# A change to a kernel

A Trainium2 kernel in Tile. Each change is traced through the code before it is run; then its result is given, and at the end why.

## The inputs

From the reference program:

~~~python
D_MODEL = 1024
BATCH = 1
SEQ = 256
DEPTH = 2
N_MIXERS = 2
N_CONV_LAYERS = (DEPTH + 1) // 2
N_ATTN_LAYERS = DEPTH // 2
D_FF = 2816
CONV_WIDTH = 31
N_HEADS = 16
HEAD_DIM = D_MODEL // N_HEADS
D_ATTN = N_HEADS * HEAD_DIM
BLOCK_Q = 128
RMS_EPS = 1e-6
LN_EPS = 1e-5
_first_inputs = first_inputs
_narrow_inputs = first_inputs
DEPTH_2 = 1
MLA_HEADS = 8
MLA_NOPE = 128
MLA_ROPE = 64
MLA_V = 128
Q_LORA = 384
KV_LORA = 256
MOBA_HEADS = 8
MOBA_HD = 128
MOBA_BLOCK = 256
MOBA_TOPK = 3
MOBA_QCHUNK = 32
Q_BLOCK = 128
CONV_W = 3
ROPE_THETA = 10000.0
EPS = 1e-6
NEG = -1e30
N_BRANCH = 2
OFF_QLAT = 0
OFF_KVLAT = OFF_QLAT + Q_LORA
OFF_KPE = OFF_KVLAT + KV_LORA
OFF_MOBA = OFF_KPE + MLA_ROPE
OFF_GATE = OFF_MOBA + 3 * MOBA_HEADS * MOBA_HD
IN_COLS = OFF_GATE + N_BRANCH * D_MODEL
F32 = jnp.float32
DEPTH_3 = 1
ATT_HEADS = 8
ATT_HEAD_DIM = 64
ATT_QK_WIDTH = ATT_HEADS * 2 * ATT_HEAD_DIM
ATT_V_WIDTH = ATT_HEADS * 2 * ATT_HEAD_DIM
SSD_EXPAND = 2
SSD_HEAD_DIM = 64
def setup_inputs(seed=0):
    out = dict(first_inputs(seed))
    for name, value in second_inputs(seed + 1).items():
        if name != "x":
            out[name + "_2"] = value
    for name, value in third_inputs(seed + 2).items():
        if name != "x":
            out[name + "_3"] = value
    return out
def setup_inputs(seed=0):
    import zlib
    import numpy as np
    out = dict(_drawn_inputs(seed))
    spreads = {}
    factors = {'attn_norm_2': 8.0,
     'b_gate_2': 8.0,
     'q_norm_2': 8.0,
     'w_uq_2': 8.0,
     'kv_norm_2': 8.0,
     'w_o_mla_2': 2.685,
     'w_o_moba_2': 2.929,
     'ffn_norm_2': 8.0,
     'conv_b_2': 8.0,
     'conv_b_3': 3.359,
     'ssd_norm_w_3': 3.728,
     'lambda_q1_3': 3.079,
     'lambda_k1_3': 3.336,
     'lambda_q2_3': 3.204,
     'lambda_k2_3': 5.418,
     'subln_w_3': 8.0,
     'norm_ffn_w_3': 2.777,
     'b_group_router_3': 5.216,
     'b_expert_router_3': 8.0,
     'final_norm_w_3': 2.75}
    for name, (base, spread) in spreads.items():
        noise = np.random.default_rng([zlib.crc32(name.encode()), seed]).standard_normal(out[name].shape)
        drawn = base * np.exp(spread * noise) if base else spread * noise
        out[name] = jnp.asarray(drawn.astype(out[name].dtype))
    for name, factor in factors.items():
        out[name] = (out[name] * factor).astype(out[name].dtype)
    return out
~~~

## The kernel

This version passes the check below. Parts that the changes do not touch are left out, as marked.

~~~python
# ... lines 1 to 6 stand in the diff
from concourse import mybir
from concourse.bass import ds
F = mybir.dt.float32
R32 = mybir.dt.float32r
I32 = mybir.dt.int32
AF = mybir.ActivationFunctionType
OP = mybir.AluOpType
AX = mybir.AxisListType
ET = mybir.EngineType
PSUM = bass.MemoryType.PSUM
P = 128
T = 256
# ... lines 19 to 25 stand in the diff
SUB = 1024
UNITS = 24
NT = 10
NA = 7
NPE = (8, 10, 12, 12, 14, 14, 18, 28)
HF = 2
LAG3 = 0
LATE = 4
WHOLE = ("up2", "wo1", "pw2", "bssd", "in2b", "omla", "out2")
NUB = 4
WV = (2, 6, 9, 11, 13)
LAGS = 1
# ... lines 38 to 43 stand in the diff
    pieces, c = [], 0
    if kp < kc:
        for c in range(0, len(sizes), 2):
            for k in range(0, kc, kp):
                pieces += [(c, c + 1, k, k + kp), (c + 1, c + 2, k, k + kp)]
        return pieces
    for n in sizes:
        pieces.append((c, c + n, 0, kc))
        c += n
    return pieces
def _pack_lin(w, cols, sizes, kp):
# ... lines 55 to 57 left out
    for c0, c1, k0, k1 in pieces:
        idx = np.concatenate(cols[c0:c1])
        blk = w[k0 * P:k1 * P][:, idx].reshape(k1 - k0, P, c1 - c0, P)
        parts.append(blk.transpose(1, 2, 0, 3).reshape(-1))
# ... lines 62 to 75 left out
def _plan():
# ... lines 77 to 84 left out
    sq = dict(kc=8, cols=_chunks(8), sizes=k8(8), kp=8)
# ... lines 86 to 120 left out
PCOLS = {}
def _param_cols(i=None):
    spec = []
    def add(name, n, f=None):
# ... lines 125 to 193 left out
RC = {}
# ... lines 195 to 207 left out
        RC[n] = (off, a.shape[1])
        off += a.shape[1]
    return np.ascontiguousarray(np.concatenate([a for _, a in parts], 1).astype(np.float32))
def prepare(i):
# ... lines 212 to 258 left out
    wr = np.concatenate([i["w_group_router_3"][0], i["w_expert_router_3"][0]], 1)
# ... lines 260 to 265 left out
ALL = ("b1_0_ffn0", "b1_0_mix", "b1_0_ffn1", "b1_1_ffn0", "b1_1_mix", "b1_1_ffn1",
       "b2_attn", "b2_ffn", "b3_mix", "moe")
def run(gen):
    for _ in gen:
        pass
def weave(n, first, second, fill, per, lag=1):
    got = []
    for i in range(n + lag):
        if i < n:
            got.append(first(i))
        if i >= lag:
            second(i - lag, got[i - lag])
        for _ in range(per):
            next(fill, None)
def newton(nc, v, y, t):
    nc.vector.tensor_scalar(out=y.bitcast(I32), in0=v.bitcast(I32), scalar1=1, scalar2=None,
                            op0=OP.logical_shift_right)
    nc.vector.tensor_scalar(out=y.bitcast(I32), in0=y.bitcast(I32), scalar1=-1.0, scalar2=1597463007.0,
                            op0=OP.mult, op1=OP.add)
    for _ in range(3):
        nc.vector.tensor_tensor(out=t, in0=y, in1=y, op=OP.mult)
        nc.vector.scalar_tensor_tensor(out=t, in0=t, scalar=-0.5, in1=v, op0=OP.mult, op1=OP.mult)
        nc.vector.scalar_tensor_tensor(out=y, in0=t, scalar=1.5, in1=y, op0=OP.add, op1=OP.mult)
# ... lines 289 to 294 stand in the diff
    def nm(self, s):
        self.n += 1
        return f"{s}_{self.n}"
    def tl(self, pool, shape, tag, dt=F, bufs=None):
        kw = {} if bufs is None else dict(bufs=bufs)
        return pool.tile(shape, dt, tag=tag, name=self.nm(tag), **kw)
    def chunks(self, n):
        us = [self.tl(self.up, [P, 4, T], "u") for _ in range((n + 3) // 4)]
        return [us[c // 4][:, c % 4] for c in range(n)]
    def tokens(self):
        return [self.tl(self.up, [P, D], "u") for _ in range(2)]
    def sm(self, tag, shape=(P, T), bufs=None, dt=F):
        return self.tl(self.sp, list(shape), tag, dt, bufs)
    def pa(self):
        return self.tl(self.pp, [P, 512], "pa", bufs=NPA)
    def pl(self):
        return self.tl(self.pp, [P, 512], "pl", bufs=8 - NPA)
    def col(self, name, j=0, n=1):
        o = PCOLS[name][0] + j
        return self.pc[:, o:o + n]
    def cst(self, name, a=0, b=None):
        o, n = CC[name]
        return _const(self.cc, self.cz, o + a, o + (n if b is None else b))
    def load_split(self, dram, off, blocks, width=P):
        nc = self.nc
        L = blocks * width
        raw = self.tl(self.wp, [P, SLOT], "raw", bufs=3)
# ... lines 322 to 324 left out
        tiles = []
        for a in range(0, blocks, per):
            n = min(per, blocks - a) * width
            wh = self.tl(self.wp, [P, SUB], "wh", R32)
            wl = self.tl(self.wp, [P, SUB], "wl", R32)
            src = raw[:, a * width:a * width + n]
            nc.scalar.activation(wh[:, :n], src, AF.Copy)
            nc.vector.tensor_tensor(out=wl[:, :n], in0=src, in1=wh[:, :n].bitcast(F), op=OP.subtract)
            tiles.append((wh, wl))
        def get(i):
            wh, wl = tiles[i // per]
# ... lines 336 to 342 stand in the diff
        pack = name not in WHOLE
        off = 0
        todo = []
        for c0, c1, k0, k1 in _lin_pieces(kc, s["sizes"], s["kp"]):
            n = (c1 - c0) * (k1 - k0)
            if c0 >= c_from and (c_to is None or c0 < c_to):
                todo.append((c0, c1, k0, k1, off))
# ... lines 350 to 353 left out
        def load():
            if len(got) < len(todo):
                c0, c1, k0, k1, off = todo[len(got)]
                got.append(self.load_split(self.ap["w_" + name], off, (c1 - c0) * (k1 - k0)))
                self.unhook()
        def mm(c, k, get, c0, k0, k1):
            wh, wl = get((c - c0) * (k1 - k0) + k - k0)
            x = xk(k)
            if one:
                st = k == 0 and not (pack and (c - c_from) % 2)
                nc.tensor.matmul(ps[c], lhsT=wh, rhs=x[:, :T], start=st, stop=False, skip_group_check=True)
# ... lines 365 to 377 left out
        if wide:
            for _ in range(wide):
                load()
            head, todo = todo[:wide], todo[wide:]
# ... lines 382 to 387 left out
            for c0, c1, *_ in head:
                epi([(c, ps.pop(c)) for c in range(c0, c1)])
            del got[:]
            yield
        for i, (c0, c1, k0, k1, off) in enumerate(todo):
            while len(got) <= i + AHEAD:
                n = len(got)
                load()
                if len(got) == n:
                    break
            get = got[i]
            for c in range(c0, c1):
                if k0 == 0:
# ... lines 401 to 406 stand in the diff
    def linear_tok(self, name, xk, epi):
        nc = self.nc
        kc, ncols, kp, N = TOK[name]
        dram = self.ap["w_" + name]
        off = 0
        for g in range(N // ncols):
            pt = [self.pl(), self.pl()]
            for k0 in range(0, kc, kp):
                get = self.load_split(dram, off, kp, ncols)
                off += P * kp * ncols
                for k in range(k0, k0 + kp):
                    wh, wl = get(k - k0)
                    x = xk(k)
# ... lines 420 to 430 left out
    def t(self):
        return self.sm("t", bufs=NT)
# ... lines 433 to 435 left out
    def evac(self, pss, outs, rb=None):
# ... lines 437 to 447 left out
    def resid2(self, scale):
        nc = self.nc
        def epi(items):
# ... lines 451 to 458 left out
    def resid(self, scale, bias=None):
        nc = self.nc
        def epi(items):
            for c, p in items:
                if bias is not None:
                    t = self.t()
                    nc.scalar.activation(t, p, AF.Identity, scale=scale, bias=self.col(bias, c))
                    nc.vector.tensor_tensor(out=self.x[:, c], in0=self.x[:, c], in1=t, op=OP.add)
                else:
                    nc.vector.scalar_tensor_tensor(out=self.x[:, c], in0=p, scalar=scale, in1=self.x[:, c],
                                                   op0=OP.mult, op1=OP.add)
        return epi
    def split(self, src, dst, scale=None):
        nc = self.nc
        hi, lo = dst[:, :T], dst[:, T:2 * T]
# ... lines 474 to 480 left out
    def split_units(self, n):
        us = [self.tl(self.up, [P, 2, 2 * T], "u", R32) for _ in range((n + 1) // 2)]
# ... lines 483 to 492 left out
            nc.tensor.matmul(ps, lhsT=self.cst("ones"), rhs=q, start=k == 0, stop=k == len(srcs) - 1)
# ... lines 494 to 558 left out
            nc.tensor.matmul(ps[:, t:t + 1], lhsT=r[:, t * P:(t + 1) * P], rhs=self.cst("ident", 0, 1),
                             start=t == 0, stop=True, skip_group_check=True)
        nc.vector.tensor_copy(rc, ps[:, 0:2])
        return rc
    def tok_epi(self, v, rc=None):
        nc = self.nc
        def epi(g, t, ps):
# ... lines 566 to 571 left out
    def ffn(self, l, j):
        nc = self.nc
        xk, r = self.scaled(f"g{l}{2 * j}")
        hs = self.split_units(22)
        def epi(items):
# ... lines 577 to 584 left out
    def conv_module(self):
        nc = self.nc
        xk, r = self.scaled("g01")
# ... lines 588 to 592 left out
        sb = self.sm("sb", (P, 1), 1)
        nc.vector.tensor_reduce(out=sb, in_=self.col("b_dw", 0, 7), axis=AX.X, op=OP.add)
        pb = self.pa()[:, 0:1]
        nc.tensor.matmul(pb, lhsT=self.cst("ones"), rhs=sb, start=True, stop=True)
# ... lines 597 to 615 left out
                nc.tensor.matmul(pm, lhsT=self.cst("ones"), rhs=y[j], start=j == 0, stop=j == 6)
        def epi(items):
# ... lines 618 to 628 left out
        nc.scalar.activation(shift, pm, AF.Identity, scale=1.0 / n7, bias=sb)
        taps(7)
        sums = self.pa()
        one = self.cst("ones", 0, 1)
# ... lines 633 to 640 left out
        for t in range(2):
            nc.tensor.matmul(sums[:, 2 + t:3 + t], lhsT=y[7][:, t * P:(t + 1) * P], rhs=one, start=False, stop=True,
                             skip_group_check=True)
        ln = self.sm("ln", (P, 10), 1)
        mu, m2, v, r2, tmp = (ln[:, 2 * a:2 * a + 2] for a in range(5))
# ... lines 646 to 661 left out
    def stick(self):
        nc = self.nc
        xk, r = self.scaled("g11")
# ... lines 665 to 670 left out
        def epi(items):
# ... lines 672 to 722 left out
    def softmax(self, parts, scale):
# ... lines 724 to 726 left out
        for i, (qa, ka) in enumerate(parts):
            nc.tensor.matmul(ps[:, 0:P], lhsT=qa[:, 0:P], rhs=ka[:, 0:P], start=i == 0, stop=i == n - 1,
                             skip_group_check=True)
            nc.tensor.matmul(ps[:, P:384], lhsT=qa[:, P:T], rhs=ka, start=False, stop=i == n - 1,
                             skip_group_check=True)
        s = self.sm("a384", (P, 384), NA)
        nc.vector.scalar_tensor_tensor(out=s, in0=ps[:, :384], scalar=-scale, in1=self.cst("big"), op0=OP.mult,
                                       op1=OP.add)
# ... lines 735 to 747 left out
            nc.tensor.transpose(pt[:, b * P:(b + 1) * P], s[:, b * P:(b + 1) * P], self.cst("ident"))
# ... lines 749 to 757 left out
    def attend(self, s, v, h, dst):
# ... lines 759 to 761 left out
        nc.tensor.matmul(pv, lhsT=v[0][:, h * P:(h + 1) * P], rhs=st[:, 0:T], start=True, stop=True,
                         skip_group_check=True)
        nc.tensor.matmul(pv[:, P:T], lhsT=v[1][:, h * P:(h + 1) * P], rhs=st[:, T:384], start=False, stop=True,
                         skip_group_check=True)
        self.split(pv, dst)
    def second_attn(self):
        nc = self.nc
        rt = self.chunks(4)
        for a in range(4):
            nc.scalar.dma_start(rt[a], self.ap["rope2"][:, a * T:(a + 1) * T])
        xk, r, _, finish = self.renormed("fg1", "an2")
# ... lines 773 to 790 left out
        for _ in range(PRE2):
# ... lines 792 to 816 left out
        ga = self.chunks(8)
        gb = self.chunks(8)
# ... lines 819 to 821 left out
        yb = self.split_units(8)
        def head_b(h):
            return self.weights([(qb[h], kb[h])], 128 ** -0.5)
        fill = chain(fill, self.gated("omla", ya, ga), self.gates("in2g", xk, gb, bias, 8, r))
        weave(8, head_b, lambda h, s: self.attend(s, vb, h, yb(h)), fill, 1)
        finish()
        run(fill)
        self.merge(ga, "omoba", yb, gb, "out2")
    def gates(self, name, xk, dst, bias, c0, r=None):
        nc = self.nc
        def epi(items):
            ts = [dst[c - c0] for c, _ in items]
            if r is not None:
                self.evac([p for _, p in items], ts, r)
            for t, (c, p) in zip(ts, items):
                kw = {} if bias is None else dict(bias=bias(c))
                nc.scalar.activation(t, p if r is None else t, AF.Tanh, scale=0.5, **kw)
        return self.linear(name, xk, epi, c0, c0 + 8)
    def gated(self, name, y, g):
        nc = self.nc
        def epi(items):
# ... lines 843 to 849 stand in the diff
            ts = [self.t() for _ in items]
            for t, (c, p) in zip(ts, items):
                nc.vector.scalar_tensor_tensor(out=t, in0=gb[c], scalar=1.0, in1=p, op0=OP.add, op1=OP.mult)
            for t, (c, _) in zip(ts, items):
                nc.vector.tensor_tensor(out=t, in0=t, in1=ga[c], op=OP.add)
# ... lines 855 to 861 stand in the diff
        for u in us:
            nc.gpsimd.memset(u[:, :pad], 0.0)
        return us
    def short_conv(self, us, taps, cw, cb, stride, cs, outs):
        nc = self.nc
        for u, c, o in zip(us, cs, outs):
            nc.scalar.activation(o, u[:, 0:T], AF.Identity, scale=self.col(cw, c), bias=self.col(cb, c))
        for q in range(1, taps):
            for u, c, o in zip(us, cs, outs):
                nc.vector.scalar_tensor_tensor(out=o, in0=u[:, q:q + T], scalar=self.col(cw, q * stride + c), in1=o,
                                               op0=OP.mult, op1=OP.add)
    def second_ffn(self):
# ... lines 874 to 877 left out
        def epi(items):
            j = items[0][0] // 2
            us = [ub[(2 * j) % NUB], ub[(2 * j + 1) % NUB]]
            for u, (_, p) in zip(us, items):
# ... lines 882 to 888 left out
        for i, _ in enumerate(self.linear("down2", hs, self.resid2(1.0), one=False)):
# ... lines 890 to 918 left out
    def third_mix(self):
# ... lines 920 to 937 left out
        for _ in range(2):
# ... lines 939 to 954 left out
        xk = self.normed(r, g12)
# ... lines 956 to 970 left out
        nc.scalar.activation(e, e, AF.Exp, scale=-1.0)
# ... lines 972 to 997 left out
        pn = self.pa()
        for t in range(2):
            nc.tensor.transpose(pn[:, 32 * t:32 * t + 32], cs[0:32, t * P:(t + 1) * P], self.cst("ident", 0, 32)[0:32])
# ... lines 1001 to 1006 left out
        ss = self.sm("ss", (P, 2, 8), 1)
# ... lines 1008 to 1020 left out
        def head2(h, s0):
# ... lines 1022 to 1024 left out
            nc.tensor.matmul(pv[:, 0:P], lhsT=st[:, 0:P], rhs=v[0][:, hs], start=True, stop=True,
                             skip_group_check=True)
            nc.tensor.matmul(pv[:, P:T], lhsT=st[:, P:T], rhs=v[0][:, hs], start=False, stop=False,
                             skip_group_check=True)
            nc.tensor.matmul(pv[:, P:T], lhsT=st[:, T:384], rhs=v[1][:, hs], start=False, stop=True,
                             skip_group_check=True)
# ... lines 1031 to 1034 left out
        ga = self.chunks(8)
        xc = self.chunks(32)
        ub = self.conv_bufs(3)
        def epi_x(items):
            cs = [c for c, _ in items]
            us = [ub[c % NUB] for c in cs]
# ... lines 1041 to 1063 left out
                nc.tensor.transpose(pt[:, t * P:(t + 1) * P], a, self.cst("ident"))
            self.split(pt[:, :T], ats(h), sub8)
        run(fill)
        gb = self.chunks(8)
# ... lines 1068 to 1095 left out
        def half(i):
            g = i // 2
            if i % 2 == 0:
                next(zp)
                pc = self.pa()
                nc.tensor.matmul(pc[:, P:384], lhsT=Bm[g][:, 0:P], rhs=Cm[g], start=True, stop=True,
                                 skip_group_check=True)
                nc.tensor.matmul(pc[:, 0:P], lhsT=Bm[g][:, P:T], rhs=Cm[g][:, P:T], start=False, stop=True,
                                 skip_group_check=True)
# ... lines 1105 to 1108 left out
            for hh in range(2):
                h = 2 * i + hh
                sg = sg2[:, hh * T:(hh + 1) * T]
                nc.tensor.matmul(sg, lhsT=sel[:, h:h + 1].to_broadcast([64, P]), rhs=hl, start=hh == 0, stop=True,
                                 skip_group_check=True)
# ... lines 1114 to 1122 left out
        def half2(i, ws):
            g = i // 2
            py = self.pa()[:, :T]
            for hh, w in enumerate(ws):
                h = 2 * i + hh
                b = 64 * hh
                nc.tensor.matmul(py[b:b + 64, :], lhsT=xdt(0, h), rhs=w[:, P:384], start=True, stop=False,
                                 skip_group_check=True)
                nc.tensor.matmul(py[b:b + 64, P:T], lhsT=xdt(1, h), rhs=w[:, 0:P], start=False, stop=True,
                                 skip_group_check=True)
# ... lines 1133 to 1135 left out
            sq = self.t()
# ... lines 1137 to 1148 left out
        for i in range(16 + LAGS):
            if i < 16:
                got.append(half(i))
            if i > LAGS:
                half3(i - LAGS - 1, sqs[i - LAGS - 1])
            if i >= LAGS:
                sqs.append(half2(i - LAGS, got[i - LAGS]))
            if i in WV:
                next(fill)
# ... lines 1158 to 1161 left out
        self.route_consts()
        run(fill)
        ys = self.split_units(16)
        for g in range(8):
            pr = self.pa()[:, :T]
            for t in range(2):
                nc.tensor.matmul(pr[:, t * P:(t + 1) * P], lhsT=r8[:, 8 * t + g:8 * t + g + 1].to_broadcast([P, P]),
                                 rhs=self.cst("ident"), start=t == 0, stop=True, skip_group_check=True)
            for c in (2 * g, 2 * g + 1):
# ... lines 1171 to 1177 stand in the diff
        nc.scalar.dma_start(self.rcn[:, :sum(n for _, n in RC.values())], self.ap["rconst"])
# ... lines 1179 to 1219 stand in the diff
        w8 = lambda: self.t()[:, :16].rearrange("p (t e) -> p t e", t=2)
        def first_max(vals, n, rev, oh, m, tmp):
            V.tensor_reduce(out=m, in_=vals, axis=AX.X, op=OP.max)
            V.tensor_tensor(out=tmp, in0=vals, in1=b2(m, n), op=OP.is_equal)
            V.tensor_tensor(out=tmp, in0=tmp, in1=rev.unsqueeze(1).to_broadcast([P, 2, n]), op=OP.mult)
            sm = self.t()[:, :2]
            V.tensor_reduce(out=sm, in_=tmp, axis=AX.X, op=OP.max)
            V.tensor_tensor(out=oh, in0=tmp, in1=b2(sm, n), op=OP.is_equal)
        gl, el = lg[:, :, 0:8], lg[:, :, 8:72]
        oh8, gm = w8(), tile1("gm", [P, 2])
        first_max(gl, 8, rk("rev8"), oh8, gm, w8())
        V.tensor_scalar(out=oh8, in0=oh8, scalar1=1.0, scalar2=1e30, op0=OP.subtract, op1=OP.mult)
        ml = w64()
        for t in range(2):
            V.tensor_tensor(out=ml[:, t].rearrange("p (g e) -> p g e", g=8),
                            in0=el[:, t].rearrange("p (g e) -> p g e", g=8),
                            in1=oh8[:, t].unsqueeze(2).to_broadcast([P, 8, 8]), op=OP.add)
        oa, ob, ca = (tile1(n, [P, 2, 64]) for n in ("oa", "ob", "ca"))
        m1, m2 = tile1("m1", [P, 2]), tile1("m2", [P, 2])
        first_max(ml, 64, rk("rev64"), oa, m1, w64())
        V.scalar_tensor_tensor(out=ml, in0=oa, scalar=-3e30, in1=ml, op0=OP.mult, op1=OP.add)
        first_max(ml, 64, rk("rev64"), ob, m2, w64())
        V.tensor_tensor(out=ca, in0=oa, in1=ob, op=OP.add)
        pc = self.pa()
        for t in range(2):
# ... lines 1245 to 1258 stand in the diff
        V.tensor_reduce(out=rank, in_=gt, axis=AX.X, op=OP.add)
        V.tensor_scalar(out=oi[:, 0:NBLK], in0=rk("jmap", p=64), scalar1=rank, scalar2=None, op0=OP.is_equal)
        pf = self.pa()
# ... lines 1262 to 1270 stand in the diff
        V.tensor_tensor(out=cn[:, 2:3], in0=cn[:, 0:1], in1=cn[:, 1:2], op=OP.add)
        po = self.pa()[0:1, 0:NBLK]
        nc.tensor.matmul(po, lhsT=cn[:, 1:2], rhs=oi[:, 0:NBLK], start=True, stop=True)
        fo = self.t()[0:1, 0:NBLK]
        V.tensor_tensor(out=fo, in0=po, in1=rk("smap", p=1), op=OP.add)
        io = tile1("io", [1, NBLK], I32)
        V.tensor_scalar(out=io, in0=fo, scalar1=512.0, scalar2=None, op0=OP.min)
        pw = tile1("pw", [P, 4, 2])
        pt = self.pa()
        for t in range(2):
            nc.tensor.matmul(pt[:, t * 64:t * 64 + 64], lhsT=rk("slt"), rhs=ca[:, t], start=t == 0, stop=True,
                             skip_group_check=True)
        nc.tensor.matmul(pt[:, 64:128], lhsT=self.cst("ones"), rhs=ca[:, 0], start=False, stop=True,
                         skip_group_check=True)
        st = self.t()[:, 0:64]
        px = self.pa()[:, 0:64]
        nc.tensor.matmul(px, lhsT=cn[:, 0:1].to_broadcast([64, P]), rhs=rk("slt64", 0, 64, 64), start=True, stop=True)
        S.copy(st, px)
        pm = w64()
        V.tensor_tensor(out=pm, in0=pt[:, 0:128].rearrange("p (t e) -> p t e", t=2),
                        in1=st.unsqueeze(1).to_broadcast([P, 2, 64]), op=OP.add)
        for j, o in enumerate((oa, ob)):
# ... lines 1293 to 1295 left out
        ss = self.cz[:, 0:1024].bitcast(R32).rearrange("p (t c) -> p t c", t=2)
        for t in range(2):
            V.tensor_scalar(out=ss[:, t], in0=rk("slot512"), scalar1=pw[:, 0, t:t + 1], scalar2=None, op0=OP.is_equal)
            V.scalar_tensor_tensor(out=ss[:, t], in0=rk("slot512"), scalar=pw[:, 1, t:t + 1],
                                   in1=ss[:, t].bitcast(F), op0=OP.is_equal, op1=OP.add)
        t8 = w8()
        V.tensor_tensor(out=t8, in0=gl, in1=b2(gm, 8), op=OP.subtract)
        S.activation(t8, t8, AF.Exp)
        gs, e2 = tile1("gs", [P, 2]), tile1("e2", [P, 2])
        V.tensor_reduce(out=gs, in_=t8, axis=AX.X, op=OP.add)
        V.tensor_tensor(out=e2, in0=m2, in1=m1, op=OP.subtract)
        S.activation(e2, e2, AF.Exp)
        V.scalar_tensor_tensor(out=gs, in0=e2, scalar=1.0, in1=gs, op0=OP.add, op1=OP.mult)
        V.reciprocal(pw[:, 2], gs)
        V.tensor_tensor(out=pw[:, 3], in0=pw[:, 2], in1=e2, op=OP.mult)
        cp, cv = tile1("cp", [P, NBLK]), self.t()[:, 0:NBLK]
        pb, pe = self.pa()[:, 0:NBLK], self.pa()[:, 0:NBLK]
        nc.tensor.matmul(pb, lhsT=cn[:, 1:2].to_broadcast([64, P]), rhs=oi[:, 0:NBLK], start=True, stop=True)
        nc.tensor.matmul(pe, lhsT=cn[:, 2:3].to_broadcast([64, P]), rhs=oi[:, 0:NBLK], start=True, stop=True)
        V.scalar_tensor_tensor(out=cp, in0=pb, scalar=rk("pmod"), in1=rk("smap"), op0=OP.add, op1=OP.add)
        V.tensor_tensor(out=cv, in0=cp, in1=pe, op=OP.is_lt)
        V.scalar_tensor_tensor(out=cp, in0=cp, scalar=1.0, in1=cv, op0=OP.add, op1=OP.mult)
# ... lines 1318 to 1324 stand in the diff
    _consts()
    _router_consts()
    nc = tc.nc
    with ExitStack() as top:
        keep = top.enter_context(tc.tile_pool(name="keep", bufs=1))
        x = keep.tile([P, 8, T], F, name="x")
        o, e = CC["negl"][0], CC["inv3"][0]
        w = sum(n for _, n in CC.values())
# ... lines 1333 to 1338 stand in the diff
            cp = ctx.enter_context(tc.tile_pool(name="cp", bufs=1))
            m.pc = cp.tile([P, PCOLS["_total"][0]], F, name="pc")
            nc.sync.dma_start(m.pc, ap["pcols"])
            for k in (0, 4):
                nc.sync.dma_start(x[:, k:k + 4], ap["xT"][:, k:k + 4])
            nc.scalar.dma_start(cc[:, 0:o], ap["consts"][:, 0:o])
            nc.scalar.dma_start(cc[:, o:], ap["consts"][:, e:])
# ... lines 1346 to 1359 stand in the diff
            nc.sync.dma_start(out, x)
def run_stage(m, s):
    if s == "b1_0_mix":
        m.conv_module()
    elif s == "b1_1_mix":
# ... lines 1365 to 1371 left out
    elif s == "b3_mix":
        m.third_mix()
    else:
        raise ValueError(s)
NSLOT = 9
# ... lines 1377 to 1413 stand in the diff
        pt = ps.tile([P, 512], F, name="pt")
        py = ps.tile([P, 512], F, name="py")
        px = ps.tile([P, 512], F, name="px")
        kb = lambda name: sb.tile([P, T], F, name=name, tag="kb", bufs=4)
        kb2 = lambda name, dt=F: sb.tile([P, 512], dt, name=name, tag="kb2", bufs=4)
        xs = tile1("xs", [P, 8, 576])
        xe = [tile1(f"xe{j}", [P, 8, 64]) for j in range(2)]
        s, h, hT = kb2("s"), kb2("h"), tile1("hT", [P, 4, 64])
        yy, cw, cw2 = kb2("yy"), kb("cw"), kb("cw2")
        xkp = tc.tile_pool(name="xk", bufs=1)
        xk = xkp.__enter__().tile([P, 2, 2, D], R32, name="xk")
        for t_ in range(2):
            for d in range(2):
                p = po[t_ * 2 + d]
                for i in range(4):
                    nc.tensor.matmul(p[:, i * P:(i + 1) * P], lhsT=x[:, 4 * d + i, t_ * P:(t_ + 1) * P],
                                     rhs=cst("ident"), start=i == 0, stop=True, skip_group_check=True)
                hi, lo = (xk[:, t_, i, d * 512:(d + 1) * 512] for i in range(2))
                S.activation(hi, p, AF.Copy, scale=r[:, t_:t_ + 1])
                V.scalar_tensor_tensor(out=lo, in0=p, scalar=r[:, t_:t_ + 1], in1=hi.bitcast(F), op0=OP.mult,
                                       op1=OP.subtract)
        V.memset(xs[:, :, 512:576], 0.0)
        for k in range(8):
            p = (py, pgu, pt)[k % 3]
            for t_ in range(2):
                for i in range(2):
                    nc.tensor.matmul(p, lhsT=xk[:, t_, i, k * P:(k + 1) * P], rhs=ss[:, t_], start=t_ + i == 0,
                                     stop=t_ + i == 2)
# ... lines 1442 to 1448 stand in the diff
            nc.gpsimd.tensor_copy(dst, xs[:, :, ds(o, 64)])
        window(0, xe[0])
        for j in range(4):
            p = (py, pt)[j // 2]
            for t_ in range(2):
                dg = kb(f"dg{j}{t_}")[:, :P]
                V.tensor_scalar(out=dg, in0=cst("ident"), scalar1=pw[:, j, t_:t_ + 1], scalar2=None, op0=OP.mult)
                o = (j % 2) * T + t_ * P
                nc.tensor.matmul(p[:, o:o + P], lhsT=cst("ones"), rhs=dg, start=o == 0, stop=True,
                                 skip_group_check=True)
            if j % 2:
                V.tensor_copy(bc[:, j - 1:j + 1], p.rearrange("p (a b) -> p a b", a=2))
        def combine(t_):
            for dh in range(2):
# ... lines 1463 to 1473 stand in the diff
            S.activation(s[64:128], pgu[0:64], AF.Silu)
            V.tensor_tensor(out=h[64:128], in0=s[64:128], in1=pgu[64:128], op=OP.mult)
            for k in range(4):
                nc.tensor.transpose(pt[:, k * 64:(k + 1) * 64], h[64:128, k * P:(k + 1) * P],
                                    cst("ident", 64, 128)[64:128])
            if pending:
                combine(1)
            V.scalar_tensor_tensor(out=cw2, in0=bc[:, 0], scalar=cp[:, b:b + 1], in1=bc[:, 2], op0=OP.is_equal,
                                   op1=OP.mult)
            V.scalar_tensor_tensor(out=cw, in0=bc[:, 1], scalar=cp[:, b:b + 1], in1=bc[:, 3], op0=OP.is_equal,
                                   op1=OP.mult)
# ... lines 1485 to 1493 stand in the diff
            load(j + 2)
            if j + 1 < NEXP:
                window(j + 1, xe[(j + 1) % 2])
# ... lines 1497 to 1503 stand in the diff
        body(1)
        with ExitStack() as nest:
            for j in range(2, NEXP):
                nest.enter_context(tc.If(n1 > j))
# ... lines 1508 to 1530 stand in the diff
                else:
                    V.tensor_scalar(out=a, in0=a, scalar1=c, scalar2=None, op0=OP.mult)
                    nc.sync.dma_start(out[t_ * P:(t_ + 1) * P, o], a)
def kernel(**inputs):
    import concourse.bacc as _bacc
    from concourse.bass_utils import run_bass_kernel_spmd as _run
# ... lines 1537 to 1540 left out
    out = nc.dram_tensor("y", (T, D), F, kind="ExternalOutput").ap()
# ... lines 1542 to 1544 left out
    return r.results[0]["y"].reshape(1, T, D)
~~~

## The check

Each version is built for the chip and then run in the instruction-level simulator with its race detector on. The run must end, and the outputs must be finite and agree with the reference within bounds. A version can fail by a data race, a semaphore race, a deadlock, NaN or inf, wrong values, a read of memory that it has not written, or a refusal by the build. The simulator fills memory that was never written with NaN and refuses most reads of bytes that still belong to an earlier tile. Tile gives a tile its slot at its first write; tiles of one tag take their slots in the order in which the code first writes them, while other ready work may be reordered; a deadlock over slots is found when the kernel is built.

## Change 1, to the kernel above

~~~diff
--- before.py
+++ after.py
@@ -1,6 +1,6 @@
 import math
 from contextlib import ExitStack
-from itertools import chain
+from itertools import chain, repeat
 import numpy as np
 import concourse.bass as bass
 import concourse.tile as tile
@@ -19,7 +19,7 @@
 D = 1024
 DFF = 2816
 NEXP = 64
-NSUB = (7, 3, 2)
+NSUB = (9, 5, 4)
 BLOCKS = [(j, 0) for j in range(NEXP)] + [(j, s + 1) for s, n in enumerate(NSUB) for j in range(n)]
 NBLK = len(BLOCKS)
 SLOT = 2048
@@ -38,6 +38,7 @@
 NPA = 4
 AHEAD = 0
 PRE2 = 4
+WAIT = 18
 def _chunks(n):
     return [np.arange(i * P, (i + 1) * P) for i in range(n)]
 def _lin_pieces(kc, sizes, kp):
@@ -289,6 +290,8 @@
 class Main:
     tabs = None
     hook = None
+    rt = None
+    rcn = None
     def __init__(self, tc, ap, ctx):
         self.tc, self.nc, self.ap, self.ctx = tc, tc.nc, ap, ctx
         self.n = 0
@@ -336,7 +339,7 @@
             o = (i % per) * width
             return wh[:, o:o + width], wl[:, o:o + width]
         return get
-    def linear(self, name, xk, epi, c_from=0, c_to=None, wide=0, one=True):
+    def linear(self, name, xk, epi, c_from=0, c_to=None, wide=0, one=True, among=None):
         nc = self.nc
         s = LIN[name]
         kc = s["kc"]
@@ -401,6 +404,8 @@
                     ps[c] = bank(c)
                 for k in range(k0, k1):
                     mm(c, k, get, c0, k0, k1)
+                    if among:
+                        next(among, None)
             if k1 == kc:
                 epi([(c, ps.pop(c)) for c in range(c0, c1)])
             yield
@@ -843,7 +848,7 @@
             for c, p in items:
                 nc.vector.scalar_tensor_tensor(out=g[c], in0=g[c], scalar=1.0, in1=p, op0=OP.add, op1=OP.mult)
         return self.linear(name, y, epi)
-    def merge(self, ga, wb, yb, gb, wo):
+    def merge(self, ga, wb, yb, gb, wo, among=None):
         nc = self.nc
         ms = self.split_units(8)
         def epi(items):
@@ -855,7 +860,7 @@
             for t, (c, _) in zip(ts, items):
                 self.split(t, ms(c), 0.5)
         run(self.linear(wb, yb, epi))
-        run(self.linear(wo, ms, self.resid(1.0)))
+        run(self.linear(wo, ms, self.resid(1.0), among=among))
     def conv_bufs(self, pad):
         nc = self.nc
         us = [self.sm("ub", (P, 30 + T), NUB) for _ in range(NUB)]
@@ -1171,7 +1176,7 @@
                 xx = xc[c]
                 nc.vector.tensor_tensor(out=xx, in0=pr, in1=xx, op=OP.mult)
                 self.split(xx, ys(c), self.col("snw", c))
-        self.merge(ga, "bssd", ys, gb, "out3")
+        self.merge(ga, "bssd", ys, gb, "out3", chain(repeat(None, WAIT), self.foresee()) if self.rt else None)
     def route_consts(self):
         nc = self.nc
         self.rcn = self.tl(self.up, [P, D], "u")
@@ -1179,41 +1184,100 @@
         self.wrb = self.tl(self.up, [P, D], "u")
         nc.scalar.dma_start(self.wrb[:, :576].rearrange("p (k e) -> p k e", k=8), self.ap["wr"])
         nc.scalar.dma_start(self.wrb[:, 576:648], self.ap["rows3"][:, 64:136].to_broadcast([P, 72]))
-    def route(self, rt):
+    def rk(self, name, a=0, b=None, p=P):
+        o, n = RC[name]
+        return self.rcn[:p, o + a:o + (n if b is None else b)]
+    def logits(self, k):
+        nc = self.nc
+        xg = self.qs[2 * k + 1]
+        nc.scalar.activation(xg, self.x[:, k], AF.Copy, scale=self.col("nf3", k))
+        for t in range(2):
+            nc.tensor.matmul(self.pls[:, 72 * t:72 * t + 72], lhsT=xg[:, t * P:(t + 1) * P],
+                             rhs=self.wrb[:, 72 * k:72 * k + 72], start=k + t == 0, stop=k in (1, 7),
+                             skip_group_check=True)
+    def foresee(self):
+        nc = self.nc
+        V = nc.vector
+        rk = self.rk
+        self.qs = self.chunks(16)
+        self.pls = self.pa()[:, 0:144]
+        b2 = lambda a, n: a.unsqueeze(2).to_broadcast([P, 2, n])
+        for k in range(2):
+            self.logits(k)
+        yield
+        lg = self.pls.rearrange("p (t e) -> p t e", t=2)
+        m, oh = self.t()[:, :2], self.t()[:, :16].rearrange("p (t e) -> p t e", t=2)
+        V.tensor_reduce(out=m, in_=lg[:, :, 0:8], axis=AX.X, op=OP.max)
+        V.tensor_tensor(out=oh, in0=lg[:, :, 0:8], in1=b2(m, 8), op=OP.is_equal)
+        V.tensor_scalar(out=oh, in0=oh, scalar1=1.0, scalar2=1e30, op0=OP.subtract, op1=OP.mult)
+        ml = self.t()[:, :P].rearrange("p (t e) -> p t e", t=2)
+        for t in range(2):
+            V.tensor_tensor(out=ml[:, t].rearrange("p (g e) -> p g e", g=8),
+                            in0=lg[:, t, 8:72].rearrange("p (g e) -> p g e", g=8),
+                            in1=oh[:, t].unsqueeze(2).to_broadcast([P, 8, 8]), op=OP.add)
+        V.tensor_reduce(out=m, in_=ml, axis=AX.X, op=OP.max)
+        V.tensor_tensor(out=ml, in0=ml, in1=b2(m, 64), op=OP.is_equal)
+        yield from repeat(None, 6)
+        pc = self.pa()
+        for t in range(2):
+            nc.tensor.matmul(pc[0:64, 0:1], lhsT=ml[:, t], rhs=self.cst("ones", 0, 1), start=t == 0, stop=t == 1)
+        key = self.t()[0:64, 0:1]
+        V.scalar_tensor_tensor(out=key, in0=pc[0:64, 0:1], scalar=64.0, in1=rk("pmod", p=64), op0=OP.mult,
+                               op1=OP.subtract)
+        yield
+        yield
+        pk = self.pa()[0:64, 0:64]
+        nc.tensor.matmul(pk, lhsT=key.to_broadcast([64, 64]), rhs=self.cst("ident", 0, 64)[0:64], start=True, stop=True)
+        gt, rank, of = self.t()[0:64, 0:64], self.t()[0:64, 0:1], self.t()[0:64, 0:2]
+        V.tensor_scalar(out=gt, in0=pk, scalar1=key, scalar2=None, op0=OP.is_gt)
+        V.tensor_reduce(out=rank, in_=gt, axis=AX.X, op=OP.add)
+        V.tensor_scalar(out=of, in0=rk("jmap", 0, 2, 64), scalar1=rank, scalar2=None, op0=OP.is_equal)
+        yield
+        yield
+        pf = self.pa()
+        nc.tensor.matmul(pf[0:1, 0:2], lhsT=rk("pmod", p=64), rhs=of, start=True, stop=True)
+        it = self.rt.tile([1, 2], I32, name="it2")
+        V.tensor_copy(it, pf[0:1, 0:2])
+        self.ahead, self.kahead = (self.rt.tile([64, 1], F, name=n) for n in ("ahead", "kahead"))
+        V.tensor_scalar(out=of, in0=of, scalar1=1024.0, scalar2=None, op0=OP.mult)
+        V.scalar_tensor_tensor(out=self.ahead, in0=of[:, 0:1], scalar=2.0, in1=of[:, 1:2], op0=OP.mult, op1=OP.add)
+        V.scalar_tensor_tensor(out=self.kahead, in0=self.ahead, scalar=64.0, in1=rk("pmod", p=64), op0=OP.mult,
+                               op1=OP.subtract)
+        self.ring = []
+        for j in range(2):
+            e = nc.values_load(it[0:1, j:j + 1], engines=[ET.SP], min_val=0, max_val=NEXP - 1,
+                               skip_runtime_bounds_check_because="the expert of a one-hot column")
+            for i in range(3):
+                us = [self.tl(self.up, [P, D], "u") for _ in range(4)]
+                for q, u in enumerate(us):
+                    o = i * 4096 + q * D
+                    nc.sync.dma_start(u, self.ap["wexp"][ds(e, 1), :, o:o + D].rearrange("o p l -> p (o l)"))
+                self.ring.append(us)
+    def route(self):
         nc = self.nc
         V, S = nc.vector, nc.scalar
-        if not hasattr(self, "rcn"):
-            self.route_consts()
-        rcn, wrb = self.rcn, self.wrb
-        wr = wrb[:, :576].rearrange("p (k e) -> p k e", k=8)
-        rb = wrb[:, 576:648]
-        def rk(name, a=0, b=None, p=P):
-            o, n = RC[name]
-            return rcn[:p, o + a:o + (n if b is None else b)]
+        rt = self.rt
+        rk = self.rk
+        rb = self.wrb[:, 576:648]
         tile1 = lambda name, shape, dt=F: rt.tile(shape, dt, name=name)
-        pls = [self.pa() for _ in range(2)]
-        pss = [self.pa() for _ in range(2)]
-        qs = self.chunks(16)
+        qs, pls = self.qs, self.pls
+        pss = self.pa()
         for k in range(8):
-            q, xg = qs[2 * k], qs[2 * k + 1]
+            q = qs[2 * k]
             S.activation(q, self.x[:, k], AF.Square)
             if k:
                 V.tensor_tensor(out=q, in0=q, in1=qs[2 * k - 2], op=OP.add)
-            S.activation(xg, self.x[:, k], AF.Copy, scale=self.col("nf3", k))
-            for t in range(2):
-                nc.tensor.matmul(pls[t][:, 0:72], lhsT=xg[:, t * P:(t + 1) * P], rhs=wr[:, k], start=k == 0,
-                                 stop=k == 7)
+            if k > 1:
+                self.logits(k)
         for t in range(2):
-            nc.tensor.matmul(pss[t][:, 0:1], lhsT=q[:, t * P:(t + 1) * P], rhs=self.cst("ones", 0, 1), start=True,
-                             stop=True)
+            nc.tensor.matmul(pss[:, t:t + 1], lhsT=q[:, t * P:(t + 1) * P], rhs=self.cst("ones", 0, 1), start=t == 0,
+                             stop=True, skip_group_check=True)
         r, v, t2 = tile1("r3", [P, 2]), tile1("v3", [P, 2]), tile1("t3", [P, 2])
-        for t in range(2):
-            V.tensor_scalar(out=v[:, t:t + 1], in0=pss[t][:, 0:1], scalar1=1.0 / D, scalar2=1e-6, op0=OP.mult,
-                            op1=OP.add)
+        V.tensor_scalar(out=v, in0=pss[:, 0:2], scalar1=1.0 / D, scalar2=1e-6, op0=OP.mult, op1=OP.add)
         newton(nc, v, r, t2)
         lg = tile1("lg", [P, 2, 72])
         for t in range(2):
-            V.scalar_tensor_tensor(out=lg[:, t], in0=pls[t][:, 0:72], scalar=r[:, t:t + 1], in1=rb, op0=OP.mult,
+            V.scalar_tensor_tensor(out=lg[:, t], in0=pls[:, 72 * t:72 * t + 72], scalar=r[:, t:t + 1], in1=rb, op0=OP.mult,
                                    op1=OP.add)
         b2 = lambda a, n: a.unsqueeze(2).to_broadcast([P, 2, n])
         w64 = lambda: self.t()[:, :P].rearrange("p (t e) -> p t e", t=2)
@@ -1245,14 +1309,15 @@
             nc.tensor.matmul(pc[0:64, 0:1], lhsT=ca[:, t], rhs=self.cst("ones", 0, 1), start=t == 0, stop=t == 1)
         cn = tile1("cn", [64, 4])
         key = self.t()[0:64, 0:1]
-        V.scalar_tensor_tensor(out=key, in0=pc[0:64, 0:1], scalar=64.0, in1=rk("pmod", p=64), op0=OP.mult,
-                               op1=OP.subtract)
+        V.scalar_tensor_tensor(out=key, in0=pc[0:64, 0:1], scalar=64.0, in1=self.kahead, op0=OP.mult, op1=OP.add)
         pk = self.pa()[0:64, 0:64]
         nc.tensor.matmul(pk, lhsT=key.to_broadcast([64, 64]), rhs=self.cst("ident", 0, 64)[0:64], start=True, stop=True)
         V.tensor_copy(cn[:, 0:1], pc[0:64, 0:1])
+        ca2 = self.t()[0:64, 0:1]
+        V.tensor_tensor(out=ca2, in0=cn[:, 0:1], in1=self.ahead, op=OP.add)
         V.tensor_copy(cn[:, 3:4], rk("pmod", p=64))
         oi = tile1("oi", [64, NBLK + 4])
-        V.tensor_scalar(out=oi[:, NBLK:], in0=rk("x64", 0, 4, 64), scalar1=cn[:, 0:1], scalar2=None, op0=OP.is_lt)
+        V.tensor_scalar(out=oi[:, NBLK:], in0=rk("x64", 0, 4, 64), scalar1=ca2, scalar2=None, op0=OP.is_lt)
         gt = self.t()[0:64, 0:64]
         V.tensor_scalar(out=gt, in0=pk, scalar1=key, scalar2=None, op0=OP.is_gt)
         rank = self.t()[0:64, 0:1]
@@ -1262,9 +1327,10 @@
         nc.tensor.matmul(pf[0:1, 0:NEXP], lhsT=cn[:, 3:4], rhs=oi[:, 0:NEXP], start=True, stop=True)
         pn = self.pa()
         nc.tensor.matmul(pn[0:1, 0:4], lhsT=self.cst("ones", 0, 1)[0:64], rhs=oi[:, NBLK:], start=True, stop=True)
-        it = tile1("it", [1, NEXP + 4], I32)
+        nc.tensor.matmul(pn[0:1, 4:6], lhsT=cn[:, 0:1], rhs=oi[:, 0:2], start=False, stop=True, skip_group_check=True)
+        it = tile1("it", [1, NEXP + 6], I32)
         V.tensor_copy(it[:, 0:NEXP], pf[0:1, 0:NEXP])
-        V.tensor_copy(it[:, NEXP:], pn[0:1, 0:4])
+        V.tensor_copy(it[:, NEXP:], pn[0:1, 0:6])
         pp = self.pa()
         nc.tensor.matmul(pp[0:64, 0:1], lhsT=rk("slt64", 0, 64, 64), rhs=cn[:, 0:1], start=True, stop=True)
         V.tensor_copy(cn[:, 1:2], pp[0:64, 0:1])
@@ -1318,7 +1384,7 @@
         V.tensor_scalar(out=cp, in0=cp, scalar1=-1.0, scalar2=None, op0=OP.add)
         nf3 = tile1("nf3", [P, 8])
         V.tensor_copy(nf3, self.col("nf3", 0, 8))
-        self.routed = dict(r=r, it=it, io=io, pw=pw, ss=ss, cp=cp, nf3=nf3)
+        self.routed = dict(r=r, it=it, io=io, pw=pw, ss=ss, cp=cp, nf3=nf3, ring=self.ring)
 def build(tc, ap, out, stages=ALL, dump=False):
     _plan()
     _param_cols()
@@ -1333,6 +1399,7 @@
         cc = keep.tile([P, o + w - e], F, name="cc")
         cz = keep.tile([P, e - o], F, name="cz")
         rts = top.enter_context(tc.tile_pool(name="rt", bufs=1))
+        up = top.enter_context(tc.tile_pool(name="up", bufs=UNITS, side="right"))
         with ExitStack() as ctx:
             m = Main(tc, ap, ctx)
             m.x, m.cc, m.cz = x, cc, cz
@@ -1346,14 +1413,19 @@
             nc.gpsimd.tensor_copy(cz[:, 0:1].bitcast(R32), x[:, 7, 0:1])
             tc.keep_in_program_order(nc.gpsimd.dma_start(cz.bitcast(R32), ap["consts"][:, o:e]))
             m.wp = ctx.enter_context(tc.tile_pool(name="wp", bufs=4))
-            m.up = ctx.enter_context(tc.tile_pool(name="up", bufs=UNITS))
+            m.up = up
             m.sp = ctx.enter_context(tc.tile_pool(name="sp", bufs=2))
             m.pp = ctx.enter_context(tc.tile_pool(name="pp", bufs=8, space=PSUM))
+            if "moe" in stages:
+                m.rt = rts
             for s in stages:
                 if s != "moe":
                     run_stage(m, s)
             if "moe" in stages:
-                m.route(rts)
+                if not m.rcn:
+                    m.route_consts()
+                    run(m.foresee())
+                m.route()
         if "moe" in stages:
             moe(tc, ap, x, cc, cz, m.routed, out)
         else:
@@ -1377,37 +1449,39 @@
 def moe(tc, ap, x, cc, cz, g, out):
     nc = tc.nc
     V, S = nc.vector, nc.scalar
-    r, it, io, pw, ss, cp, nf3 = (g[n] for n in ("r", "it", "io", "pw", "ss", "cp", "nf3"))
+    r, it, io, pw, ss, cp, nf3, ring = (g[n] for n in ("r", "it", "io", "pw", "ss", "cp", "nf3", "ring"))
     with ExitStack() as ctx:
         early = ctx.enter_context(tc.tile_pool(name="early", bufs=1))
         bc = early.tile([P, 4, T], F, name="bc")
         xe2 = early.tile([P, 8, 64], F, name="xe2")
         first = ctx.enter_context(tc.tile_pool(name="first", bufs=1))
-        ring = [first.tile([P, 4096], F, name=f"ring{j}") for j in range(3)]
+        big = [first.tile([P, 4096], F, name=f"ring{j}") for j in range(6, NSLOT - 1)]
         sb = ctx.enter_context(tc.tile_pool(name="moe", bufs=1))
         ps = ctx.enter_context(tc.tile_pool(name="moep", bufs=1, space=PSUM))
         ctx.enter_context(tc.manual_schedule())
         def cst(name, a=0, b=None):
             o, n = CC[name]
             return _const(cc, cz, o + a, o + (n if b is None else b))
-        ring += [sb.tile([P, 4096], F, name=f"ring{j}") for j in range(3, NSLOT - 1)]
+        ring = [[(u, 0) for u in us] for us in ring] + [[(b, q * D) for q in range(4)] for b in big]
         wx = ap["wexp"]
         def load(j):
             if j >= NEXP:
                 return
             e = nc.values_load(it[0:1, j:j + 1], engines=[ET.SP], min_val=0, max_val=NEXP - 1,
                                skip_runtime_bounds_check_because="the expert of a one-hot column")
-            kw = dict(cond=n1 > j) if j > 1 else {}
             for i in range(3):
-                nc.sync.dma_start(ring[(3 * j + i) % NSLOT],
-                                  wx[ds(e, 1), :, i * 4096:(i + 1) * 4096].rearrange("o p l -> p (o l)"), **kw)
-        n1 = None
-        load(0)
-        load(1)
+                slot = ring[(3 * j + i) % NSLOT]
+                w = D if slot[0][0] is not slot[1][0] else 4096
+                for o in range(0, 4096, w):
+                    nc.sync.dma_start(slot[o // D][0][:, :w],
+                                      wx[ds(e, 1), :, i * 4096 + o:i * 4096 + o + w].rearrange("o p l -> p (o l)"),
+                                      cond=n1 > j)
         n1, n2, n3, n4 = (nc.values_load(it[0:1, NEXP + i:NEXP + i + 1], min_val=lo, max_val=hi,
                                          skip_runtime_bounds_check_because="256 tokens with two experts each")
-                          for i, (lo, hi) in enumerate(((2, NEXP), (0, NSUB[0]), (0, NSUB[1]), (0, NSUB[2]))))
+                          for i, (lo, hi) in enumerate(((2, NEXP), (2, NSUB[0]), (2, NSUB[1]), (2, NSUB[2]))))
         more = (n2, n3, n4)
+        c01 = [nc.values_load(it[0:1, NEXP + 4 + j:NEXP + 5 + j], min_val=0, max_val=T,
+                              skip_runtime_bounds_check_because="an expert's tokens") for j in range(2)]
         tile1 = lambda name, shape, dt=F: sb.tile(shape, dt, name=name)
         po = [ps.tile([P, 512], F, name=f"po{j}") for j in range(4)]
         pgu = ps.tile([P, 512], F, name="pgu")
@@ -1442,7 +1516,8 @@
             S.activation(xs[:, k, 0:512], p, AF.Copy, scale=nf3[:, k:k + 1])
         xkp.__exit__(None, None, None)
         last = ctx.enter_context(tc.tile_pool(name="last", bufs=1))
-        ring.append(last.tile([P, 4096], F, name=f"ring{NSLOT - 1}"))
+        big = last.tile([P, 4096], F, name=f"ring{NSLOT - 1}")
+        ring.append([(big, q * D) for q in range(4)])
         def window(b, dst):
             o = nc.values_load(io[0:1, b:b + 1], engines=[ET.Pool], min_val=0, max_val=512,
                                skip_runtime_bounds_check_because="at most 512")
@@ -1463,11 +1538,13 @@
                 nc.tensor.matmul(po[t_ * 2 + dh], lhsT=cw[64 * dh:64 * dh + 64, t_ * P:(t_ + 1) * P],
                                  rhs=yy[64 * dh:64 * dh + 64, :], start=False, stop=True, skip_group_check=True)
         def block(j, b, xj, pending):
-            wg, wu, wd = [ring[(3 * j + i) % NSLOT] for i in range(3)]
+            def w(i, o):
+                u, a = ring[(3 * j + i) % NSLOT][o // D]
+                return u[:, a + o % D:a + o % D + 512]
             for k in range(8):
-                nc.tensor.matmul(pgu[0:64], lhsT=xj[:, k], rhs=wg[:, k * 512:(k + 1) * 512], start=k == 0,
+                nc.tensor.matmul(pgu[0:64], lhsT=xj[:, k], rhs=w(0, k * 512), start=k == 0,
                                  stop=k == 7)
-                nc.tensor.matmul(pgu[64:128], lhsT=xj[:, k], rhs=wu[:, k * 512:(k + 1) * 512], start=k == 0,
+                nc.tensor.matmul(pgu[64:128], lhsT=xj[:, k], rhs=w(1, k * 512), start=k == 0,
                                  stop=k == 7)
             if pending:
                 combine(0)
@@ -1485,9 +1562,9 @@
             V.tensor_tensor(out=cw, in0=cw, in1=cw2, op=OP.add)
             S.copy(hT, pt[:, :T].rearrange("p (k e) -> p k e", k=4))
             for k in range(4):
-                nc.tensor.matmul(py[0:64], lhsT=hT[:, k], rhs=wd[:, k * 1024:k * 1024 + 512], start=k == 0,
+                nc.tensor.matmul(py[0:64], lhsT=hT[:, k], rhs=w(2, k * 1024), start=k == 0,
                                  stop=k == 3)
-                nc.tensor.matmul(py[64:128], lhsT=hT[:, k], rhs=wd[:, k * 1024 + 512:k * 1024 + 1024], start=k == 0,
+                nc.tensor.matmul(py[64:128], lhsT=hT[:, k], rhs=w(2, k * 1024 + 512), start=k == 0,
                                  stop=k == 3)
             S.copy(yy, py)
         def body(j):
@@ -1497,7 +1574,7 @@
             subs = [(s_, b) for b, (j_, s_) in enumerate(BLOCKS) if j_ == j and s_]
             block(j, j, xe[j % 2], j > 0)
             for s_, b in subs:
-                with tc.If(more[s_ - 1] > j):
+                with tc.If(c01[j] > 64 * s_ if j < 2 else more[s_ - 1] > j):
                     window(b, xe2)
                     block(j, b, xe2, True)
         body(0)
@@ -1508,23 +1585,22 @@
                 body(j)
         for t_ in range(2):
             combine(t_)
-        fr = ring[0][:, :D]
-        y = ring[2].rearrange("p (t d) -> p t d", t=4)
+        fr, junk, *y = (u for u, _ in ring[0])
         nc.sync.dma_start(fr, ap["fin3"].to_broadcast([P, D]))
         sq, v, r2, t2 = tile1("sq", [P, 4]), tile1("fv", [P, 2]), tile1("r2", [P, 2]), tile1("t2", [P, 2])
         for t_ in range(2):
             for dh in range(2):
                 p = po[t_ * 2 + dh]
-                S.activation(ring[1][:, :512], p, AF.Square, accum_out=sq[:, 2 * t_ + dh:2 * t_ + dh + 1])
+                S.activation(junk[:, :512], p, AF.Square, accum_out=sq[:, 2 * t_ + dh:2 * t_ + dh + 1])
                 o = slice(dh * 512, dh * 512 + 512)
-                V.tensor_tensor(out=y[:, t_, o], in0=p, in1=fr[:, o], op=OP.mult)
+                V.tensor_tensor(out=y[t_][:, o], in0=p, in1=fr[:, o], op=OP.mult)
         V.tensor_tensor(out=v, in0=sq[:, 0:4:2], in1=sq[:, 1:4:2], op=OP.add)
         V.tensor_scalar(out=v, in0=v, scalar1=1.0 / D, scalar2=1e-6, op0=OP.mult, op1=OP.add)
         newton(nc, v, r2, t2)
         for t_ in range(2):
             for dh in range(2):
                 o = slice(dh * 512, dh * 512 + 512)
-                a, c = y[:, t_, o], r2[:, t_:t_ + 1]
+                a, c = y[t_][:, o], r2[:, t_:t_ + 1]
                 if dh:
                     S.activation(a, a, AF.Copy, scale=c)
                     nc.scalar.dma_start(out[t_ * P:(t_ + 1) * P, o], a)
~~~

### Trace

1. Hunks in order.
- Import of `repeat`; `NSUB` (9,5,4), so `NBLK` goes from 76 to 82; `WAIT = 18`; class defaults `rt`, `rcn`.
- `linear` and `merge` gain `among`, advanced once after each `mm`; `third_mix` passes 18 empty steps and then `foresee()` to the `out3` linear.
- New `logits(k)`: writes `qs[2k+1]` (tag "u"), accumulates into `self.pls` (tag "pa").
- New `foresee`: four "u" tiles, `pls`, `pc`, `pk`, `pf` ("pa"), "t" tiles, `it2`, `ahead`, `kahead`, 24 "u" tiles as `self.ring`.
- `route`: reuses `qs` and `pls`, one `pss` bank, `kahead` in the ranking, `ca2` against the thresholds, `pn[0:1, 4:6]`, `it` two columns wider.
- `build`: pool `up` moves to `top`, `side="right"`; `m.rt = rts`.
- `moe`: ring slots 0-5 are "u" tiles, slots 6-7 in `first`, slot 8 in `last`; `load(0)` and `load(1)` removed; `c01`; `w(i, o)`; the final norm uses the four tiles of `ring[0]`.

2. Timing of `foresee`. The plan of `out3` is left out, apart from `sq = dict(kc=8, cols=_chunks(8), ...)`. With that shape `next(among, None)` runs 8 × 8 = 64 times. Calls 1-18 are empty. Call 19 (c=2, k=2) issues `logits(0)` and `logits(1)`. Call 20 issues the vector block and takes the first of six repeats, which end at call 25. Call 26 issues `pc`, call 28 `pk`, call 30 `pf` and the ring loads. The generator ends at call 30 of 64, so `self.ring`, `self.ahead` and `self.kahead` exist before `route`.

3. Is `x[:, k]` final when `logits(0)` and `logits(1)` read it? `epi` runs after all chunks c0..c1 of a piece. At call 19, chunks 0 and 1 have passed `resid` only if the first piece has at most two chunks. The sizes from `k8(8)` are left out. `out3` is not in `WHOLE`, so `pack` pairs chunks, which fits pieces of two. This stays open and can only give wrong values.

4. Flags on `pls`. `start=k + t == 0` sets first_mm only at k=0, t=0. The Trainium skill, page "PSUM — Partial Sum Buffer", states that this clears the bits of the whole bank on the written quadrants, and that later groups on disjoint columns then overwrite first and accumulate afterwards. Columns 72:144 overwrite at k=0, t=1 and add for k=1..7. The `stop` at k=1 has no effect on the bits. The vector reads of `lg` in between change no bits. `pss` (t=0 starts, t=1 uses column 1) and `pn[0:1, 4:6]` after the start on `pn[0:1, 0:4]` follow the same idiom.

5. Slots of "pa" (`NPA = 4`). `pls` is held from call 19 to the `lg` writes in `route`, which leaves three slots. `pc`, `pk` and `pf` are each read once by the next vector instruction and then released. `bank(c)` is left out; a packed pair needs one bank, which fits beside them. No cycle forms here.

6. Ranking values. `of` is one-hot for ranks 0 and 1. After scaling, `ahead` is 2048 for rank 0 and 1024 for rank 1, and `kahead = 64·ahead − pmod`. In `route` the key is `64·count + kahead`. A count is at most 256, so 64·256 = 16384 lies below 65536 and the two foreseen experts keep ranks 0 and 1. They match the weights loaded from `it2`. `ca2` exceeds every threshold for both, so `n1..n4 ≥ 2`, matching the new lower bounds. `NSUB` grows by 2 for this reason. `c01` holds their true counts, and `c01[j] > 64 * s_` gates their extra blocks. All values stay below 2^24.

7. Operand legality. Each new vector instruction has at most one PSUM tensor input (`lg`, `pc`, `pk`, `pf`). `it2` is an int32 SBUF destination. `oi` has 86 columns. `w(i, o)` with o=512 gives `u[:, 512:1024]`, inside a `[P, D]` tile. In `load`, a `big` slot has `slot[0][0] is slot[1][0]`, so one 4096-wide DMA fills it.

8. Slots of "u". `UNITS = 24` and `bufs=UNITS`. `foresee` takes 2 × 3 × 4 = 24 ring tiles of tag "u". All 24 are read in `moe`: `block(0, ...)` reads slots 0-2, `block(1, ...)` reads slots 3-5, and `ring[0]` serves the final norm. None is released before `moe`. The ring therefore needs all 24 slots at once, so every other "u" tile must be released before the 24th ring tile is written. That is possible only if those tiles finish without needing a "u" slot themselves.

9. Which other "u" tiles finish? `ms` (4 tiles) is released at the end of `out3`. `rcn` and `wrb` are read through `route`. `qs = self.chunks(16)` is four tiles, `us[c // 4]`. `logits(0)` writes `qs[1]` and `logits(1)` writes `qs[3]`, both in `us[0]`. `us[1]`, `us[2]` and `us[3]` get no write in `foresee`. Their first writes are `S.activation(q, self.x[:, k], AF.Square)` in `route` at k=2, 4 and 6 (`qs[4]`, `qs[8]`, `qs[12]`).

10. Does the order of first writes close a cycle? A tile gets its slot at its first write, and tiles of one tag are first written in code order. The order for "u" is `rcn`, `wrb`, `us[0]`, ring tiles 1-24, `us[1]`, `us[2]`, `us[3]`. After `out3`, `rcn`, `wrb` and `us[0]` hold 3 slots, and ring tiles 1-21 take the other 21. Ring tile 22 waits for a release.
- `us[0]` is last read at k=2 by `V.tensor_tensor(out=q, in0=q, in1=qs[2 * k - 2])`, where `q = qs[4]` lies in `us[1]`. That needs `us[1]` written.
- `wrb` is read by `logits(2..7)`, whose `xg` lies in `us[1..3]`.
- `rcn` is read by `rk(...)` calls downstream of `lg`, which needs `logits(7)`.
- `us[1]` is ordered behind ring tile 24.
- Ring tiles 1-21 are read only in `moe`, whose blocks need `ss`, `io` and `cp` from `route`.

Ring tile 22 waits on `us[0]`, `wrb` or `rcn`. Each of those waits on `us[1]`, and `us[1]` waits on ring tiles 22-24. No holder can release on any schedule.

11. Removed block. `load(0)` and `load(1)` go, together with their dependency on `it`. The replacement DMAs write pool tiles, and Tile orders them before the matmul reads. `load(2)` targets slots 6-8, and slot 8 is appended before `body(0)`. `load(3)` refills slots 0-2 through four D-wide DMAs each.

12. Space. `up` (24 × 4 KiB = 96 KiB) now lives through `moe` and replaces six 16 KiB ring tiles, also 96 KiB. `rt` grows by a few small tiles. The sizes of `cc`, `cz` and `pc` are not shown, so a total cannot be formed. `big` now occupies 32 KiB in `first` where 48 KiB stood.

13. Weighing. The cycle of step 10 follows from printed lines and holds on every schedule, and a slot deadlock is found when the kernel is built. It ranks above the open value question of step 3, which needs a run, and above a space refusal, which step 12 does not establish. The forecast is a deadlock over the "u" slots at build time.

Verdict before the run: it deadlocks (chance of passing: 7 in 100).

### Result

The version deadlocked.

~~~text
DeadlockException: Deadlock detected!
Tile u_3557_21020 (needed by I-21024, InstDMACopy from kernel.py::1254) is waiting for a slot of tag 'u' of pool 'up' (bufs=24); all of that tag's slots are held by u_3413_20032, u_3414_20034, u_3521_20897, u_3536_20976, u_3537_20977, u_3538_20978, u_3539_20979, u_3540_20984, u_3541_20985, u_3542_20986, u_3543_20987, u_3544_20992, u_3545_20993, u_3546_20994, u_3547_20995, u_3548_21003, u_3549_21004, u_3550_21005, u_3551_21006, u_3552_21011, u_3553_21012, u_3554_21013, u_3555_21014, u_3556_21019.
If the tiles on a line above must be live at the same time, raise bufs= for their tag or give some of them another tag.
  line 1618, in kernel: with tile.TileContext(nc) as tc:
~~~

## Trying a fix

Step 10 found it. u_3557 is ring tile 22; the 24 holders are rcn (u_3413), wrb (u_3414), us[0] (u_3521) and ring tiles 1-21 (u_3536 to u_3556). One repair is to let route run without another "u" slot, with qs kept within us[0].

~~~diff
--- before.py
+++ after.py
@@ -1200,5 +1200,5 @@
         V = nc.vector
         rk = self.rk
-        self.qs = self.chunks(16)
+        self.qs = self.chunks(4) * 4
         self.pls = self.pa()[:, 0:144]
         b2 = lambda a, n: a.unsqueeze(2).to_broadcast([P, 2, n])
~~~

The 16 entries of qs now share one tile. Its squares alternate between chunks 0 and 2 and its scaled copies between 1 and 3, so no sum reads a chunk that it has lost, and Tile orders each reuse after its readers. Then route can finish and free rcn, wrb and us[0] for ring tiles 22-24. Space does not grow. The open risks are the piece size of step 3 and a fault in moe that the deadlock hid; a pass is likelier. Chance of passing: 80 in 100.

The patched version passed the check.

The run confirms that one `qs` tile removes the slot cycle and that the open risks of the forecast did not fail the check; the patched version was not run on a chip. The patch cures the fault. It gives up room for overlap: each chunk is now reused after two values of `k`. Ring tiles 22-24 still wait for releases in `route`. By the slot count, first-writing all four `qs` tiles before the ring would also break the cycle; that was not run.

## Why change 1 failed

The rule comes from the check's description: a tile takes its slot at its first write, and tiles of one tag are first written in code order. A tile may therefore wait for a slot only if at least one holder can be released without that tile's first write or a later first write of the same tag. Before the change, the ring lived in pools `first`, `moe` and `last`, so it never competed with the `qs` tiles of `route` for the slots of `up`.

On a chip. The build stops while the instructions are being ordered, so no program exists and nothing reaches a chip.

The trace in hindsight. Steps 8, 9 and 10 decided it, and they hold.

Step 2's count of 64 calls rested on the left-out plan of `out3`. Steps 3 and 5 rested on the left-out `k8` and `bank(c)`.

Step 3's doubt about reading `x[:, 0]` and `x[:, 1]` early is settled for the simulator, since the patched version keeps `WAIT = 18` and the same reads of `x` in `logits`. The same pass settles the space doubt of step 12 and the "pa" count of step 5.

To carry over. When a change adds long-lived tiles to a tag, find each tile whose first write must wait for a slot. Check that at least one holder at that point can be released without that tile and without any tile of the tag first written after it.
